# A change to a kernel

A Trainium2 kernel in raw Bass. Each change is traced through the code before it is run; then its result is given, and at the end why.

## The inputs

From the reference program:

~~~python
D_MODEL = 1024
BATCH = 1
SEQ = 256
DEPTH = 1
GRID_W = 64
N_DIFF_HEADS = 4
DIFF_HEAD_DIM = 64
DIFF_V_DIM = 2 * DIFF_HEAD_DIM
ROPE_THETA = 500000.0
ROPE_DIM = DIFF_HEAD_DIM // 4
Q_BLOCK = 128
N_NA_HEADS = 8
NA_HEAD_DIM = 64
NA_KR_MAX = 8
NA_KC = 16
A_QK_W = N_DIFF_HEADS * 2 * DIFF_HEAD_DIM
A_V_W = N_DIFF_HEADS * DIFF_V_DIM
B_W = N_NA_HEADS * NA_HEAD_DIM
IN_W = 2 * A_QK_W + A_V_W + 3 * B_W + 2 * D_MODEL
PEER_HEADS = 8
PEER_N_KEYS = 128
PEER_N_EXPERTS = PEER_N_KEYS * PEER_N_KEYS
PEER_QUERY_DIM = 256
PEER_TOPK = 16
PEER_TOKEN_BLOCK = 128
EPS = 1e-6
kernel_name = "hybrid_diffattn_natten_peer_block"
_drawn_inputs = setup_inputs
def setup_inputs(seed: int = 0) -> dict:
    key = jax.random.key(seed)
    ks = jax.random.split(key, 20)
    f32 = jnp.float32
    nrm = lambda k, shape, scale: jax.random.normal(k, shape, f32) * scale
    return {
        "x": nrm(ks[0], (BATCH, SEQ, D_MODEL), 1.0),
        "w_in": nrm(ks[1], (DEPTH, D_MODEL, IN_W), D_MODEL ** -0.5),
        "w_proj_a": nrm(ks[2], (DEPTH, A_V_W, D_MODEL), A_V_W ** -0.5),
        "w_proj_b": nrm(ks[3], (DEPTH, B_W, D_MODEL), B_W ** -0.5),
        "w_out": nrm(ks[4], (DEPTH, D_MODEL, D_MODEL), D_MODEL ** -0.5),
        "norm_mix": 1.0 + nrm(ks[5], (DEPTH, D_MODEL), 0.02),
        "norm_ffn": 1.0 + nrm(ks[6], (DEPTH, D_MODEL), 0.02),
        "norm_final": 1.0 + nrm(ks[7], (D_MODEL,), 0.02),
        "lambda_q1": nrm(ks[8], (DEPTH, DIFF_HEAD_DIM), 0.1),
        "lambda_k1": nrm(ks[9], (DEPTH, DIFF_HEAD_DIM), 0.1),
        "lambda_q2": nrm(ks[10], (DEPTH, DIFF_HEAD_DIM), 0.1),
        "lambda_k2": nrm(ks[11], (DEPTH, DIFF_HEAD_DIM), 0.1),
        "diff_subln": 1.0 + nrm(ks[12], (DEPTH, DIFF_V_DIM), 0.02),
        "na_rpb": nrm(ks[13], (DEPTH, N_NA_HEADS, 2 * NA_KR_MAX - 1, 2 * NA_KC - 1), 0.1),
        "peer_w_query": nrm(ks[14], (DEPTH, D_MODEL, PEER_HEADS * PEER_QUERY_DIM), D_MODEL ** -0.5),
        "peer_sub_keys": nrm(ks[15], (DEPTH, PEER_HEADS, 2, PEER_N_KEYS, PEER_QUERY_DIM // 2), (PEER_QUERY_DIM // 2) ** -0.5),
        "peer_u": nrm(ks[16], (DEPTH, PEER_N_EXPERTS, D_MODEL), D_MODEL ** -0.5),
        "peer_v": nrm(ks[17], (DEPTH, PEER_N_EXPERTS, D_MODEL), 0.5),
    }
def setup_inputs(seed=0):
    import zlib
    import numpy as np
    out = dict(_drawn_inputs(seed))
    spreads = {}
    factors = {'norm_final': 2.866, 'lambda_k1': 4.413, 'lambda_q2': 4.713}
    for name, (base, spread) in spreads.items():
        noise = np.random.default_rng([zlib.crc32(name.encode()), seed]).standard_normal(out[name].shape)
        drawn = base * np.exp(spread * noise) if base else spread * noise
        out[name] = __import__('jax').numpy.asarray(drawn.astype(out[name].dtype))
    for name, factor in factors.items():
        out[name] = (out[name] * factor).astype(out[name].dtype)
    return out
~~~

## The kernel

This version passes the check below. Parts that the changes do not touch are left out, as marked.

~~~python
from contextlib import ExitStack
import numpy as np
import concourse.bass as bass
from concourse import mybir
F32 = mybir.dt.float32
F32R = mybir.dt.float32r
U32 = mybir.dt.uint32
ALU = mybir.AluOpType
ACT = mybir.ActivationFunctionType
AX_X = mybir.AxisListType.X
P = 128
T = 256
TB = T // P
D = 1024
C = D // P
DH = 64
HA = 4
HB = 8
GRID_W, KC, KR_MAX = 64, 16, 8
ROWS = T // GRID_W
PH, NK, TOPK = 8, 128, 16
HP = PH * 2
EPS = 1e-6
LAM_INIT = 0.8 - 0.6 * float(np.exp(-0.0))
SCALE = DH ** -0.5
SINK = -3.0e38
MASKED = -1.0e30
T_QA, T_KA, T_VA = 0, HA, 2 * HA
T_QB = 3 * HA
T_KB, T_VB = T_QB + 4, T_QB + 8
T_GATE = T_QB + 12
T_PROJ = T_GATE + 16
T_OUT = T_PROJ + C
T_QUERY = T_OUT + C
T_U = T_QUERY + HP
NE_TILES = NK
T_V = T_U + NE_TILES
T_END = T_V + NE_TILES
RAW = 4
RING = 4
STORE_LAG = 5
LEAD = 3
UNROLL = 8
BY_BLOCK = 3
UNITS_A, UNITS_B = 8, 8
SLOT_A, SLOT_B = T_QB, T_GATE + 1
DVE_FRONT = (1, T_QUERY + 3)
ROPE_AT = {5: (0, 0), 6: (0, 1), 9: (1, 0), 10: (1, 1)}
BIAS_PARTS = 8
HALF_ROT = DH // 8
ROTATED = [(d + HALF_ROT) % (2 * HALF_ROT) if d < 2 * HALF_ROT else d for d in range(32)]
WARM = 12
N_COL = 2 * C + 1
WHOLE_LAG = 2
HALF = C // 2
RCOL_AT = 6
Y_AT = {T_GATE + 1: 0, T_GATE + 2: 1}
GTOK = 4
GSUB = 2
G_STEPS = (P - 16) // GTOK
G_FIRST = 41
G_LAST = G_FIRST + (G_STEPS - 1) // 3 * 8 + (G_STEPS - 1) % 3 * 3
ZERO_PARTS = 32
ZERO_COLS = NK * NK // ZERO_PARTS
HOTS = 4
DVE_LO = 16
EXP_AT = (11, 26)
TURN_AT = 39
LO_LEAD = 2
SCAN_LAG = 6
TINY = 1.0e-30
SHORT_X, SHORT_Y = 4, 4
N_CAND = SHORT_X * TOPK + (TOPK - SHORT_X) * SHORT_Y
APART = 16
NU = T - APART
GROUPS = 4
PER_GROUP = APART // GROUPS
DOTS_U = 12
RANKS_U = DOTS_U // GROUPS
DOT_TILES_U = (49, 55, 65, 68, 79, 84, 92, 97, 105, 111, 119, 124)
XROW_AT = 6
U_BUFS, V_BUFS = 4, 4
DOT_TILES = (10, 22, 38, 50)
DOT_GROUPS = (4, 7, 11, 14)
GELU_GROUPS = (2, 16)
SHARE_GROUPS = (3, 17)
ROW_TILES = (2, 9, 16, 23, 33, 39, 45, 51, 57, 63, 69, 75, 81, 87, 93, 99)
ROUND_TILES = (32, 56, 80, 104)
H_GROUP = 15
TAKE_GROUP = 28
PICK_TILE = 120
WIDE = 4
def dot_at(i):
    return DOT_TILES_U.index(i) if i in DOT_TILES_U else None
def row_token(m):
    return m % GROUPS * PER_GROUP + m // GROUPS
def g_step_at(i):
    at = i - G_FIRST
    if at < 0 or at % 8 not in (0, 3, 6):
        return None
    k = at // 8 * 3 + at % 8 // 3
    return k if k < G_STEPS else None
CONST = {}
_at = 0
for _name, _n in (("ident", P), ("cos", T), ("sin", T), ("iota16", 16), ("mask", GRID_W), ("part", 1)):
    CONST[_name] = (_at, _at + _n)
    _at += _n
N_CONST = _at
def unit_slot(n):
    return SLOT_A + n if n < UNITS_A else SLOT_B + n - UNITS_A
def units_at(slot, lag):
    return [n for n in range(UNITS_A + UNITS_B) if unit_slot(n) + lag == slot]
def token_pair(t):
    return T_VA <= t < T_QB or T_VB <= t < T_GATE
def bank_of(t):
    return (t // 2) % 2 if token_pair(t) else t % 2
def last_use(t):
    return max((x for x in range(t) if bank_of(x) == bank_of(t)), default=None)
def evac_engine(t):
    dve = lambda x: T_QB <= x < T_VB or T_GATE <= x < T_QUERY
    same = [x for x in range(t + 1) if dve(x) == dve(t)]
    return dve(t), len(same)
def act_takings(t):
    return sum(not evac_engine(x)[0] for x in range(t))
def build(nc, stream, urows, vrows, const, keys, bias, lamv, gfin, h1_dram, x_dram, a_dram, g_dram, out):
    with ExitStack() as top:
        def psum(name, shape):
            return top.enter_context(nc.psum_tensor(name, shape, F32))
        def sem(name):
            return top.enter_context(nc.semaphore(name))
        def sbs(stack, name, shape, dt=F32):
            return stack.enter_context(nc.sbuf_tensor(name, shape, dt))
# ... lines 133 to 137 left out
        with ExitStack() as front:
# ... lines 139 to 143 left out
            ones = sbs(front, "ones", [P, P])
            nmx = sbs(front, "nmx", [P, 16, 2])
            zs = sbs(front, "zs", [P, 16, 2])
            rz = sbs(front, "rz", [P, 16, 2])
# ... lines 148 to 150 left out
            with ExitStack() as mixer:
                qkT = sbs(mixer, "qkT", [P, 16, T])
                gates = sbs(mixer, "gates", [P, 16, T])
                vtok = sbs(mixer, "vtok", [P, TB, 8, P])
                biasm = sbs(mixer, "biasm", [P, TB, HB, T])
                prob = sbs(mixer, "prob", [P, 2, 2, T])
                dif = sbs(mixer, "dif", [P, 2, T])
                probT = sbs(mixer, "probT", [P, 2, 2 * T])
# ... lines 159 to 189 left out
        G = sbs(top, "G", [P, NU - P, NK])
# ... lines 191 to 195 left out
        def piece(at, n):
            return held[:, at:at + n, :].rearrange("p a b -> p (a b)")
# ... lines 198 to 235 left out
        nothing = hot1[:, 0, 0, :]
# ... lines 237 to 242 left out
        def K(name):
            a, b = CONST[name]
            return cst[:, a:b]
        ident = K("ident")
        pO = [psum("pO0", [P, 512]), psum("pO1", [P, 512])]
        pSS = psum("pSS", [P, 2, 512])
        pS = [pSS[:, 0, :], pSS[:, 1, :]]
        pTT = psum("pTT", [P, 2, 512])
        pT = [pTT[:, 0, :], pTT[:, 1, :]]
        pG = [pSS, pTT]
        pM = [psum("pM0", [P, 512]), psum("pM1", [P, 512])]
        banks = [pT[0], pT[1], pM[0][:], pM[1][:], pO[0][:], pO[1][:]]
        wide = [banks[c][:, 0:2 * NU].rearrange("p (q n) -> p q n", q=2) for c in range(WIDE)]
        acc = [banks[c][:, NU:NU + T] for c in range(WIDE)] + [banks[WIDE + (c - WIDE) // 2][:, c % 2 * T:(c % 2 + 1) * T] for c in range(WIDE, C)]
        end7 = pM[1][:, 0:NU]
        ends = [[pSS[:, q, :] for q in range(2)], [pTT[:, q, :] for q in range(2)]]
        sums = [pO[0][:, 0:1], pM[0][:, 0:1]]
        raw_landed = [sem(f"raw_landed{s}") for s in range(RAW)]
# ... lines 261 to 294 left out
        scores_done = sem("scores_done")
        scores_taken = sem("scores_taken")
        max_ready = sem("max_ready")
        exp_done = sem("exp_done")
# ... lines 299 to 371 left out
            def load_x(q):
                at = slice(N_COL + 2 * q * T if q else 0, N_COL + (2 * q + 2) * T)
                sp.dma_start(xcol[:, at], const["xcol"][:, at]).then_inc(x_landed[q], 16)
# ... lines 375 to 384 left out
            def load(t, s, row):
                sp.wait_ge(lo_ready, t - RAW + 1)
                sp.dma_start(raw[s][:], row).then_inc(raw_landed[s], 16)
# ... lines 388 to 408 left out
            def store(i, s2):
                sp.wait_ge(evac_act, i + (act_takings(T_U) + 1))
                sp.dma_start(a_dram[i] if isinstance(i, int) else a_dram[bass.ds(i, 1)], ast[s2][:, 0:NU]).then_inc(a_stored[s2], 16)
            def load_xrow(j):
                if j >= 4:
                    sp.wait_ge(dots_done, j - 3)
                sp.dma_start(xrow[j % 4], x_dram[row_token(j):row_token(j) + 1, :].to_broadcast([P, D])).then_inc(xrow_landed[j % 4], 16)
# ... lines 416 to 436 left out
            def load_v(i, s):
                row = vrows[i] if isinstance(i, int) else vrows[bass.ds(i, 1)]
                sp.wait_ge(lo_ready, i + (T_V - RAW + 1))
                sp.dma_start(raw[s][:], row).then_inc(raw_landed[s], 16)
            def load_a(i, s):
                sp.wait_ge(w_ready, i - 3)
                sp.dma_start(aring[s], a_dram[bass.ds(i, 1)] if not isinstance(i, int) else a_dram[i]).then_inc(a_landed[s], 16)
                sp.dma_start(gring[s], g_tiles[bass.ds(i, 1)] if not isinstance(i, int) else g_tiles[i]).then_inc(g_landed[s], 16)
# ... lines 445 to 453 left out
            def groups(first, end):
                with sp.Fori(first, end) as g:
                    for s in range(RAW):
                        load_v(g * RAW + s, s)
                        load_a(g * RAW + s, s)
# ... lines 459 to 480 left out
            def low(t, s):
                pool.wait_ge(hi_ready, t)
                pool.tensor_tensor(wlo[s], raw[s][:], whi[s].bitcast(F32), ALU.subtract).then_inc(lo_ready, 1)
# ... lines 484 to 486 left out
            def gather_u(j):
                if j >= U_BUFS:
                    pool.wait_ge(dots_done, j - U_BUFS + 1)
                s = row_token(j)
                pool.indirect_dma_start(urow[j % U_BUFS], None, urows, bass.IndirectOffsetOnAxis(uoff[:, s:s + 1], 0)).then_inc(urow_landed[j % U_BUFS], 16)
            def gather_v(m):
                r = m // GROUPS
                if r:
                    pool.wait_ge(rounds_done, r)
                s = row_token(m)
                pool.indirect_dma_start(urow[U_BUFS + m % V_BUFS], None, picked, bass.IndirectOffsetOnAxis(uoff[:, s:s + 1], 0)).then_inc(urow_landed[U_BUFS + m % V_BUFS], 16)
# ... lines 498 to 527 left out
        def _(act):
            def hi(t, s, turn):
                act.wait_ge(raw_landed[s], turn * 16)
                if not (isinstance(t, int) and t < RING):
                    act.wait_ge(tile_done, t - RING + 1)
                act.activation(whi[s], raw[s][:], ACT.Copy).then_inc(hi_ready, 1)
            def landings(t):
                return t // RAW + 1
            def hi_at(t):
                if t < T_END:
                    hi(t, t % RING, landings(t))
            def gained_hi(gain0, c):
                act.activation((yhi if gain0 else xhi)[:, c, :], xT[:, c, :], ACT.Copy, scale=col[:, gain0 + c:gain0 + c + 1]).then_inc(gain_hi, 1)
            def rms_root(k):
                act.wait_ge(meansq, k)
                act.activation(rstd[:], rstd[:], ACT.Sqrt).then_inc(root, 1)
            def normed_hi(c):
                act.wait_ge(normed, c + 1)
                act.activation(xhi[:, c, :], gates[:, c, :], ACT.Copy).then_inc(norm_hi, 1)
            def tanh_gate(j):
                act.wait_ge(evac_dve, evac_engine(T_GATE + j)[1])
                act.activation(gates[:, j, :], gates[:, j, :], ACT.Tanh, scale=0.5).then_inc(gated, 1)
            for q in range(2):
                at = slice(N_COL + 2 * q * T if q else 0, N_COL + (2 * q + 2) * T)
                act.dma_start(xcol[:, at], const["xcol"][:, at]).then_inc(x_landed[q], 16)
            act.preload_act_table(ACT.Sqrt)
# ... lines 554 to 556 left out
            def raw_copy(k):
                act.wait_ge(tile_done, k + 1)
                act.activation(qkT[:, k, :], pO[k % 2][:, 0:T], ACT.Copy, scale=SCALE if k < HA else 1.0).then_inc(evac_act, 1)
            for half in range(2):
                part = slice(half * HALF, (half + 1) * HALF)
                act.wait_ge(raw_landed[1], 16)
                act.activation(whi[1][:, part], raw[1][:, part], ACT.Copy).then_inc(hi_ready if half else second_hi, 1)
# ... lines 564 to 567 left out
            for k in range(T_PROJ):
# ... lines 569 to 572 left out
                if k < T_VA:
                    if k == 3:
                        rms_root(1)
                        act.wait_ge(lam_sums, 1)
                        act.activation(lam[:, 2:4], lam[:, 0:2], ACT.Exp).then_inc(lam_exps, 1)
                elif token_pair(k) and k % 2:
                    act.wait_ge(tile_done, k + 1)
                    if k == T_VA + 1:
                        act.wait_ge(rcol_ready, 1)
                    v = k - 1 - T_VA if k < T_QB else k - 1 - T_VB + HA
                    for b in range(TB):
                        last = act.activation(vtok[:, b, v:v + 2, :], pO[bank_of(k)][:, b * 2 * P:(b + 1) * 2 * P].rearrange("p (v n) -> p v n", v=2),
                                              ACT.Copy, scale=rcol[:, b:b + 1])
                    last.then_inc(evac_act, 2)
                if k > T_GATE:
                    tanh_gate(k - 1 - T_GATE)
                for n in units_at(k - 1, 3):
                    if n < UNITS_A:
                        act.wait_ge(pv_done, n + 1)
                        act.activation(gates[:, n // 2, n % 2 * P:(n % 2 + 1) * P], pM[n % 2][:, 0:P], ACT.Square, accum_out=ssA[:, 1, n:n + 1])
                        act.activation(oA[:, n // HA, n % HA, :], pM[n % 2][:, 0:P], ACT.Copy).then_inc(pv_taken, 1)
                    else:
                        act.wait_ge(pv_done, n + 1)
                        act.activation(yhi[:, HA + (n - UNITS_A) % HA, (n - UNITS_A) // HA * P:((n - UNITS_A) // HA + 1) * P], pM[n % 2][:, 0:P], ACT.Copy).then_inc(yb_hi, 1)
                for n in units_at(k, 1):
                    if n >= UNITS_A:
                        act.wait_ge(inverse_ready, n - UNITS_A + 1)
                        for m in range(2):
                            act.activation(prob[:, n % 2, m, :], prob[:, n % 2, m, :], ACT.Copy, scale=rz[:, n, m:m + 1]).then_inc(prob_normed, 1)
                for n in units_at(k, 0):
                    act.wait_ge(max_ready, n + 1)
                    if n >= 2:
                        if n - 2 < UNITS_A:
                            act.wait_ge(dif_ready, n - 1)
                        else:
                            act.wait_ge(probs_turned, n - 1)
                    for m in range(2):
                        src = pS[m][:, 0:T] if n < UNITS_A else prob[:, n % 2, m, :]
                        act.activation(prob[:, n % 2, m, :], src, ACT.Exp, bias=nmx[:, n, m:m + 1],
                                       accum_out=zs[:, n, m:m + 1]).then_inc(exp_done, 1)
                if k == T_GATE - 1:
                    act.wait_ge(ya_meansq, 1)
                    act.activation(ssA[:, 0, :], ssA[:, 0, :], ACT.Sqrt).then_inc(ya_root, 1)
                if k in Y_AT:
                    j = Y_AT[k]
                    act.wait_ge(y_full, j + 1)
                    act.activation(yhi[:, 0:HA, j * P:(j + 1) * P], yf[:], ACT.Copy).then_inc(y_hi, 1)
            for k in range(T_PROJ, T_QUERY):
                hi_at(k + LEAD)
                if k == T_PROJ:
                    tanh_gate(2 * C - 1)
                if k < T_OUT:
                    j = k - T_PROJ
                    act.wait_ge(m_full, j + 1)
                    act.activation(mhi[:, j, :], mfull[:, j % 2, :], ACT.Copy).then_inc(m_hi, 1)
                elif k == T_OUT:
                    act.preload_act_table(ACT.Sqrt)
                if k >= T_OUT:
                    act.wait_ge(evac_dve, evac_engine(k)[1])
                    gained_hi(C, k - T_OUT)
                    act.activation(gates[:, k - T_OUT, :], xT[:, k - T_OUT, :], ACT.Square).then_inc(squares, 1)
            def take_scores(hp):
                act.wait_ge(key_scores, hp + 1)
                if hp == 0:
                    act.wait_ge(rcol_ready, 2)
                for b in range(TB):
                    last = act.activation(sc[:, b, hp, :], pS[hp % 2][:, b * NK:(b + 1) * NK], ACT.Copy, scale=rcol[:, b:b + 1])
                last.then_inc(sbank_taken, 1)
            for k in range(T_QUERY, T_U):
# ... lines 642 to 656 left out
            def gelu(i):
                act.wait_ge(tile_done, T_U + i + 1)
                if i >= 2:
                    act.wait_ge(a_stored[i % 2], 16 * (i // 2))
                act.activation(ast[i % 2][:, 0:NU], pO[i % 2][:, 0:NU], ACT.Gelu).then_inc(evac_act, 1)
            def low_hots(u):
                act.wait_ge(hots_ready, u + 1)
                last = None
                for tok in range(GSUB):
                    at = u * GSUB + tok
                    last = act.activation(ghots[u % HOTS][:, tok, 1, :], ghots[u % HOTS][:, tok, 0, :].bitcast(F32), ACT.Copy,
                                          scale=routeT[:, 2, at:at + 1])
                last.then_inc(low_hots_ready, 1)
# ... lines 670 to 693 left out
            def w_hi(i, s):
                act.wait_ge(w_ready, i + 1)
                act.wait_ge(tile_done, i + (T_V - RING + 1))
                act.activation(ghi[s % RING], wfull[s % 2], ACT.Copy).then_inc(ghi_ready, 1)
# ... lines 698 to 703 left out
            def groups(first, end):
                with act.Fori(first, end) as g:
                    for s in range(4):
                        hi(g * 4 + (s + T_V + LEAD), (s + LEAD) % RING, g + landings(T_V + s + LEAD))
                        w_hi(g * 4 + (s + 2), s + 2)
            def gelu_dots(part):
                act.wait_ge(dots_done, APART if part else DOTS_U)
                at = slice(DOTS_U, APART) if part else slice(0, DOTS_U)
                act.activation(dots[:, at], dots[:, at], ACT.Gelu).then_inc(dots_gelu, 1)
            groups(1, GELU_GROUPS[0])
# ... lines 714 to 717 left out
            act.wait_ge(rounds_done, PER_GROUP)
            act.activation(ysum.rearrange("p (b n) -> p b n", b=2), pSS[:], ACT.Copy).then_inc(ysum_ready, 1)
            groups(TAKE_GROUP, NE_TILES // 4 - 1)
            for i in range(NE_TILES - 4, NE_TILES - 2):
# ... lines 722 to 724 left out
            def gained(c):
                return act.activation(hg[:, c, :], hT[:, c, :], ACT.Copy, scale=gfc[:, c:c + 1])
# ... lines 727 to 748 left out
        def _(dve):
            order = [0]
            def mark(ins):
                order[0] += 1
                ins.then_inc(dve_order, 1)
                return order[0]
            def link(ins):
                dve.wait_ge(dve_order, mark(ins))
            def low_w(t):
                dve.wait_ge(hi_ready, t)
                dve.tensor_tensor(wlo[t % RING], raw[t % RING][:], whi[t % RING].bitcast(F32), ALU.subtract).then_inc(lo_ready, 1)
            def low_front(t):
                if DVE_FRONT[0] <= t < DVE_FRONT[1]:
                    low_w(t)
            def gained_low(gain0, c):
                done = (C if gain0 else 0) + c + 1
                dve.wait_ge(gain_hi, done)
                hi, lo = (yhi, ylo) if gain0 else (xhi, xlo)
                dve.scalar_tensor_tensor(lo[:, c, :], xT[:, c, :], col[:, gain0 + c:gain0 + c + 1], hi[:, c, :].bitcast(F32),
                                         ALU.mult, ALU.subtract).then_inc(gain_lo, 1)
            def rms(k):
                dve.wait_ge(ssq_done, k)
                dve.tensor_scalar(rstd[:], (pS[1] if k == 1 else pM[0])[:, 0:T], 1.0 / D, EPS, ALU.mult, ALU.add).then_inc(meansq, 1)
                dve.wait_ge(root, k)
                dve.reciprocal(rstd[:], rstd[:]).then_inc(rstd_ready, 1)
                dve.wait_ge(rstd_ready, k)
            def normed_full(gain0, c):
                dve.scalar_tensor_tensor(gates[:, c, :], xT[:, c, :], col[:, gain0 + c:gain0 + c + 1], rstd[:],
                                         ALU.mult, ALU.mult).then_inc(normed, 1)
            def normed_low(c):
                dve.wait_ge(normed, c + 1)
                dve.wait_ge(norm_hi, c + 1)
                dve.tensor_tensor(xlo[:, c, :], gates[:, c, :], xhi[:, c, :].bitcast(F32), ALU.subtract).then_inc(norm_lo, 1)
            for half in range(2):
                dve.wait_ge(raw_landed[0] if half else head_landed, 16)
                part = slice(half * HALF, (half + 1) * HALF)
                dve.tensor_copy(whi[0][:, part], raw[0][:, part]).then_inc(head_hi, 1)
                dve.wait_ge(head_hi, half + 1)
# ... lines 787 to 799 left out
            def lambda_sums():
                dve.wait_ge(const_landed, 16 * 3)
                for m in range(2):
                    link(dve.tensor_tensor(mtmp[:, m, 0:DH], rtmp[:, m, 0:DH], rtmp[:, m, DH:2 * DH], ALU.mult))
                dve.tensor_reduce(lam[:, 0:2], mtmp[:, :, 0:DH], AX_X, ALU.add).then_inc(lam_sums, 1)
            def lambda_rest():
                dve.wait_ge(lam_exps, 1)
                link(dve.tensor_tensor(lam[:, 4:5], lam[:, 3:4], lam[:, 2:3], ALU.subtract))
                link(dve.tensor_scalar(lam[:, 5:6], lam[:, 4:5], -LAM_INIT, None, ALU.add))
                link(dve.tensor_scalar(lam[:, 6:7], col[:, 2 * C:2 * C + 1], 1.0 - LAM_INIT, None, ALU.mult))
            def take_turned(n):
                if n >= 2:
                    dve.wait_ge(pv_done, n - 1)
                dve.wait_ge(probs_turned, n + 1)
                w = T if n < UNITS_A else 2 * T
                dve.tensor_copy(probT[:, n % 2, 0:w], pT[n % 2][:, 0:w]).then_inc(turned_taken, 1)
            def pair_low(n):
                u = n - UNITS_A
                dve.wait_ge(yb_hi, u + 1)
                at = (slice(None), HA + u % HA, slice(u // HA * P, (u // HA + 1) * P))
                dve.tensor_tensor(ylo[at], pM[n % 2][:, 0:P], yhi[at].bitcast(F32), ALU.subtract).then_inc(yb_lo, 1)
            def y_parts(j, t):
                dve.wait_ge(y_turned, j + 1)
                if j:
                    dve.wait_ge(y_lo, j)
                dve.tensor_scalar(yf[:], pT[j % 2].rearrange("p (h t) -> p h t", h=HA), lam[:, 6:7], None, ALU.mult).then_inc(y_full, 1)
                low_front(t)
                dve.wait_ge(y_full, j + 1)
                dve.wait_ge(y_hi, j + 1)
                at = (slice(None), slice(0, HA), slice(j * P, (j + 1) * P))
                dve.tensor_tensor(ylo[at], yf[:], yhi[at].bitcast(F32), ALU.subtract).then_inc(y_lo, 1)
            bview = biasm[:].rearrange("p b h (r c) -> p b (h r) c", c=GRID_W)
            tables = mfull
            def rope(half, part):
                raws = qkT[:, half * HA:(half + 1) * HA, :]
                turned = oB[:].rearrange("p b h v -> p (b h v)")
                turned3 = turned.rearrange("p (h t) -> p h t", t=T)
# ... lines 837 to 845 left out
            for k in range(T_PROJ + 1):
                if k in ROPE_AT and ROPE_AT[k][0]:
                    rope(*ROPE_AT[k])
                if 0 < k < T_QB:
# ... lines 850 to 858 left out
                if k == RCOL_AT:
                    dve.wait_ge(rstd_turned, 1)
                    dve.tensor_copy(rcol[:], pTT[:, :, 0:1].rearrange("p b o -> p (b o)")).then_inc(rcol_ready, 1)
                if k in ROPE_AT and not ROPE_AT[k][0]:
                    rope(*ROPE_AT[k])
                if T_QB <= k < T_VB or T_GATE <= k < T_PROJ:
                    dve.wait_ge(tile_done, k + 1)
                    taken = qkT[:, k - T_QB + 8, :] if k < T_VB else gates[:, k - T_GATE, :]
                    dve.tensor_tensor(taken, pO[k % 2][:, 0:T], rstd[:], ALU.mult).then_inc(evac_dve, 1)
                for n in units_at(k - 1, 3):
                    if n >= UNITS_A:
                        pair_low(n)
                for n in units_at(k, 1):
                    dve.wait_ge(exp_done, 2 * (n + 1))
                    if n < UNITS_A:
                        link(dve.reciprocal(rz[:, n, :], zs[:, n, :]))
                        if n >= 2:
                            dve.wait_ge(probs_turned, n - 1)
                        link(dve.tensor_scalar(rtmp[:, 0, :], prob[:, n % 2, 1, :], rz[:, n, 1:2], lam[:, 5:6], ALU.mult, ALU.mult))
                        dve.scalar_tensor_tensor(dif[:, n % 2, :], prob[:, n % 2, 0, :], rz[:, n, 0:1], rtmp[:, 0, :],
                                                 ALU.mult, ALU.add).then_inc(dif_ready, 1)
                        dve.wait_ge(dif_ready, n + 1)
                    else:
                        dve.reciprocal(rz[:, n, :], zs[:, n, :]).then_inc(inverse_ready, 1)
                for n in units_at(k, 0):
                    dve.wait_ge(scores_done, n + 1)
                    if n < UNITS_A:
                        dve.tensor_reduce(nmx[:, n, :], pSS[:, :, 0:T], AX_X, ALU.max, negate=True).then_inc(max_ready, 1)
                    else:
                        h, b = (n - UNITS_A) % HA, (n - UNITS_A) // HA
                        if n == UNITS_A:
                            dve.wait_ge(bias_masked, TB * ROWS)
                        if n - 2 >= UNITS_A:
                            dve.wait_ge(probs_turned, n - 1)
                        dve.scalar_tensor_tensor(prob[:, n % 2, :, :], pSS[:, :, 0:T], SCALE,
                                                 biasm[:, b, 2 * h:2 * h + 2, :], ALU.mult, ALU.add).then_inc(scores_taken, 1)
                        dve.wait_ge(scores_taken, n - UNITS_A + 1)
                        dve.tensor_reduce(nmx[:, n, :], prob[:, n % 2, :, :], AX_X, ALU.max, negate=True).then_inc(max_ready, 1)
                for n in units_at(k, 2):
                    take_turned(n)
                if T_QB <= k < T_PROJ and k not in Y_AT:
                    low_front(k + LEAD)
                if T_VB <= k < T_GATE:
                    dve.wait_ge(bias_landed, 16 * BIAS_PARTS)
                    for part in (2 * (k - T_VB), 2 * (k - T_VB) + 1):
                        view = bview[:, part // ROWS, (part % ROWS) * HB:(part % ROWS + 1) * HB, :]
                        dve.tensor_tensor(view, view, K("mask").unsqueeze(1).to_broadcast([P, HB, GRID_W]), ALU.add).then_inc(bias_masked, 1)
                if k == T_GATE - 1:
                    dve.wait_ge(pv_taken, UNITS_A)
                    flat = oA[:].rearrange("p b h v -> p (b h) v")
                    dve.tensor_scalar(ssA[:, 0, :], ssA[:, 1, :], 1.0 / P, EPS, ALU.mult, ALU.add).then_inc(ya_meansq, 1)
                    dve.wait_ge(ya_root, 1)
                    link(dve.reciprocal(ssA[:, 1, :], ssA[:, 0, :]))
                    dve.tensor_tensor(flat, flat, ssA[:, 1, :].unsqueeze(2).to_broadcast([P, TB * HA, P]), ALU.mult).then_inc(y_ready, 1)
                if k in Y_AT:
                    y_parts(Y_AT[k], k + LEAD)
# ... lines 915 to 930 left out
            def add_square(c):
                dve.wait_ge(squares, c + 2)
                ins = dve.tensor_tensor(gates[:, 0, :], gates[:, 0, :], gates[:, c, :], ALU.add)
                if c == C - 2:
                    ins.then_inc(squares_added, 1)
                else:
                    link(ins)
# ... lines 938 to 947 left out
            def more_low(n):
                for _ in range(n):
                    low_w(at_lo[0])
                    at_lo[0] += 1
            def top16_both(vals, idx, src, work, lows=0):
                first = [mark(dve.max(vals[b][:, 0:8], src[b])) for b in range(TB)]
                left = []
                for b in range(TB):
                    dve.wait_ge(dve_order, first[b])
                    dve.max_index(idx[b][:, 0:8], vals[b][:, 0:8], src[b])
                    left.append(mark(dve.match_replace(work[b], vals[b][:, 0:8], src[b], SINK)))
                second = []
                if lows:
                    more_low(lows)
                for b in range(TB):
                    dve.wait_ge(dve_order, left[b])
                    second.append(mark(dve.max(vals[b][:, 8:16], work[b])))
                done = None
                for b in range(TB):
# ... lines 967 to 969 left out
            def best_keys(pairs, lows=0):
                dve.wait_ge(sbank_taken, max(hp for hp, _ in pairs) + 1)
                return top16_both([top_v[:, b, hp, :] for hp, b in pairs], [top_i[:, b, hp, :] for hp, b in pairs],
                                  [sc[:, b, hp, :] for hp, b in pairs], [scm[:, x, :] for x in range(len(pairs))], lows)
# ... lines 974 to 1004 left out
            for b in range(TB):
# ... lines 1006 to 1037 left out
                dve.wait_ge(dve_order, found)
                link(dve.scalar_tensor_tensor(pick_x[:, 0, b], pick_f[:, b], float(SHORT_X - split // SHORT_Y), places[:, 1], ALU.add, ALU.max))
                link(dve.tensor_scalar(places[:, 1], pick_x[:, 0, b], float(SHORT_Y), float(split - SHORT_X * SHORT_Y), ALU.mult, ALU.add))
                link(dve.scalar_tensor_tensor(pick_f[:, b], pick_x[:, 0, b], float(TOPK), places[:, 1], ALU.mult, ALU.min))
                link(dve.tensor_tensor(pick_x[:, 1, b], places[:, 0], pick_f[:, b], ALU.subtract))
                for q in range(2):
# ... lines 1044 to 1049 left out
                    dve.wait_ge(dve_order, found)
                    found = mark(dve.tensor_reduce(route[:, b, q].rearrange("p h k -> p (h k)"), eq[:], AX_X, ALU.add))
                    more_low(2 * b)
                    dve.wait_ge(dve_order, found)
# ... lines 1054 to 1057 left out
                dve.wait_ge(pick_exp, b + 1)
                link(dve.tensor_reduce(gsum[:, 0, b], route[:, b, 2], AX_X, ALU.add))
                link(dve.reciprocal(inverse, gsum[:, 0, b]))
                share = inverse.unsqueeze(2).to_broadcast([P, PH, TOPK])
# ... lines 1062 to 1078 left out
            def one_hots(u):
                if u >= HOTS:
                    dve.wait_ge(g_done, u - HOTS + 1)
                two = slice(u * GSUB, (u + 1) * GSUB)
                dve.tensor_tensor(hots[u % HOTS], routeT[:, 1, two].unsqueeze(2).to_broadcast([P, GSUB, P]),
                                  iota.unsqueeze(1).to_broadcast([P, GSUB, P]), ALU.is_equal)
                last = None
                for tok in range(GSUB):
                    at = slice(u * GSUB + tok, u * GSUB + tok + 1)
                    last = dve.tensor_scalar(ghots[u % HOTS][:, tok, 0, :], iota, routeT[:, 0, at], ghiT[:, at].bitcast(F32), ALU.is_equal, ALU.mult)
                last.then_inc(hots_ready, 1)
            def add_low(k):
                dve.wait_ge(g_copied, k + 1)
                at = G[:, k * GTOK:(k + 1) * GTOK, :]
                dve.tensor_tensor(at, pG[k % 2][:].rearrange("p b (t h i) -> p (b t) h i", t=GSUB, h=2)[:, :, 1], at, ALU.add).then_inc(gbanks_free, 1)
            def dot(j):
                dve.wait_ge(xrow_landed[j % 4], 16 * (j // 4 + 1))
                dve.wait_ge(urow_landed[j % U_BUFS], 16 * (j // U_BUFS + 1))
                dve.scalar_tensor_tensor(urow[j % U_BUFS], urow[j % U_BUFS], 1.0, xrow[j % 4], ALU.mult, ALU.mult, accum_out=dots[:, j:j + 1]).then_inc(dots_done, 1)
            def gates_apart(part):
                if part == 0:
                    link(dve.memset(shares, 0.0))
                dve.wait_ge(dots_gelu, part + 1)
                ranks = slice(RANKS_U, PER_GROUP) if part else slice(0, RANKS_U)
                dve.tensor_tensor(shares_at[:, :, ranks], share1.rearrange("p (j q) -> p j q", j=GROUPS)[:, :, ranks],
                                  dots.rearrange("p (q j) -> p j q", j=GROUPS)[:, :, ranks], ALU.mult).then_inc(shares_ready, 1)
            def weights(i, s, turn):
                mine = G[:, :, i:i + 1] if isinstance(i, int) else G[:, :, bass.ds(i, 1)]
                dve.wait_ge(a_landed[s], turn * 16)
                dve.tensor_tensor(wfull[s % 2][:, P:NU], aring[s][:, P:NU], mine.rearrange("p t o -> p (t o)"), ALU.mult)
                if isinstance(i, int) and i < RING:
                    dve.wait_ge(g_first[i], 16)
                else:
                    dve.wait_ge(g_landed[s], (turn - 1) * 16)
                dve.tensor_tensor(wfull[s % 2][:, 0:P], aring[s][:, 0:P], gring[s], ALU.mult).then_inc(w_ready, 1)
            def low(i, s):
                dve.wait_ge(w_ready, i + 1)
                dve.wait_ge(ghi_ready, i + 1)
                dve.tensor_tensor(glo[s % RING], wfull[s % 2], ghi[s % RING].bitcast(F32), ALU.subtract).then_inc(glo_ready, 1)
            def v_low(i, s):
                dve.wait_ge(hi_ready, i + T_V)
                dve.tensor_tensor(wlo[s], raw[s][:], whi[s].bitcast(F32), ALU.subtract).then_inc(lo_ready, 1)
            def next_parts(i, s, turn):
                dve.wait_ge(glo_ready, i + 1)
                if not isinstance(i, int) or i + 2 < NE_TILES:
                    weights(i + 2, (s + 2) % 4, turn)
                low(i + 1, s + 1)
                if not isinstance(i, int) or i + LEAD < NE_TILES:
                    v_low(i + LEAD, (s + LEAD) % RING)
# ... lines 1128 to 1155 left out
            def groups(first, end):
                with dve.Fori(first, end) as g:
                    for s in range(4):
                        next_parts(g * 4 + s, s, g + ((s + 2) // 4 + 1))
# ... lines 1160 to 1181 left out
            def fold(c, other):
                return dve.tensor_tensor(sq[:, c, :], sq[:, c, :], sq[:, other, :], ALU.add)
# ... lines 1184 to 1215 left out
        def _(pe):
            def split_product(dst, terms):
                last = None
                for c, (sh, sl, mh, ml) in enumerate(terms):
                    for q, (st, mv) in enumerate(((sh, mh), (sh, ml), (sl, mh))):
                        last = pe.matmul(dst, st, mv, start=(c == 0 and q == 0), stop=(c == len(terms) - 1 and q == 2))
                return last
            def tile_wait(t):
                pe.wait_ge(lo_ready, t + 1)
                if last_use(t) is not None:
                    by_dve, count = evac_engine(last_use(t))
                    pe.wait_ge(evac_dve if by_dve else evac_act, count)
            def tile(s, bank, mh, ml):
                return split_product(pO[bank][:, 0:T], [(whi[s][:, c, :], wlo[s][:, c, :], mh[:, c, :], ml[:, c, :]) for c in range(C)])
# ... lines 1230 to 1238 left out
                    if c < C:
                        pe.wait_ge(high[0], high[1] + c + 1)
                        pe.matmul(dst, whi[s][:, c, :], mh[:, c, :], start=c == 0, stop=False)
                        pe.matmul(dst, wlo[s][:, c, :], mh[:, c, :], start=False, stop=False)
                    e = c - WHOLE_LAG
                    if e >= 0:
                        pe.wait_ge(low[0], low[1] + e + 1)
                        last = pe.matmul(dst, whi[s][:, e, :], ml[:, e, :], start=False, stop=e == C - 1)
                return last
            def token_tiles(s, bank, b):
                tok = slice(b * P, (b + 1) * P)
                return split_product(pO[bank][:, b * 2 * P:(b + 1) * 2 * P],
                                     [(xhi[:, c, tok], xlo[:, c, tok], whis[:, s:s + 2, c, :], wlos[:, s:s + 2, c, :]) for c in range(C)])
            def square_sum(bank, k):
                pe.wait_ge(squares_added, k)
                ins = pe.matmul(bank[:, 0:T], ones[:], gates[:, 0, :], start=True, stop=k == 1)
                if k == 2:
                    pe.wait_ge(squares, C + 1)
                    ins = pe.matmul(bank[:, 0:T], ones[:], gates[:, C - 1, :], start=False, stop=True)
                ins.then_inc(ssq_done, 1)
            def scores(n):
                if 1 <= n <= UNITS_A:
                    pe.wait_ge(exp_done, 2 * n)
                elif n > UNITS_A:
                    pe.wait_ge(scores_taken, n - UNITS_A)
                last = None
                u = n if n < UNITS_A else n - UNITS_A
                h, b = u % HA, u // HA
                q0, k0 = (0, HA) if n < UNITS_A else (8, 12)
                if n == 0:
                    pe.wait_ge(roped, 2)
                if n == UNITS_A:
                    pe.wait_ge(evac_dve, evac_engine(T_VB - 1)[1])
                    pe.wait_ge(evac_act, evac_engine(T_GATE - 1)[1])
                for m in range(2):
                    rows = slice(m * DH, (m + 1) * DH)
                    last = pe.matmul(pS[m][:, 0:T], qkT[rows, q0 + h, b * P:(b + 1) * P], qkT[rows, k0 + h, :],
                                     start=True, stop=True)
                last.then_inc(scores_done, 1)
            def turn(n):
                if n >= 2:
                    pe.wait_ge(turned_taken, n - 1)
                last = None
                if n < UNITS_A:
                    pe.wait_ge(dif_ready, n + 1)
                    for kb in range(TB):
                        last = pe.transpose(pT[n % 2][:, kb * P:(kb + 1) * P], dif[:, n % 2, kb * P:(kb + 1) * P], ident)
                else:
                    pe.wait_ge(prob_normed, 2 * (n - UNITS_A + 1))
                    if n < UNITS_A + 2:
                        pe.wait_ge(y_full, 2)
                    for m in range(2):
                        for kb in range(TB):
                            last = pe.transpose(pT[n % 2][:, m * T + kb * P:m * T + (kb + 1) * P], prob[:, n % 2, m, kb * P:(kb + 1) * P], ident)
                last.then_inc(probs_turned, 1)
            def times_v(n):
                pe.wait_ge(turned_taken, n + 1)
                if 2 <= n < UNITS_A + 2:
                    pe.wait_ge(pv_taken, n - 1)
                elif n >= 2:
                    pe.wait_ge(yb_lo, n - 1 - UNITS_A)
                last = None
# ... lines 1301 to 1313 left out
            def turn_y(j):
                if j == 0:
                    pe.wait_ge(y_ready, 1)
                    pe.wait_ge(turned_taken, UNITS_A)
                last = None
                for h in range(HA):
                    last = pe.transpose(pT[j][:, h * P:(h + 1) * P], oA[:, j, h, :], ident)
                last.then_inc(y_turned, 1)
            def two_tiles():
                dst = [pO[t][:, 0:T] for t in range(2)]
                def high(t, c):
                    return pe.matmul(dst[t], whi[t][:, c, :], xhi[:, c, :], start=c == 0, stop=False)
                def low(t, c, stop=False):
                    return pe.matmul(dst[t], wlo[t][:, c, :], xhi[:, c, :], start=False, stop=stop)
                def rest(t, c, stop=False):
                    pe.wait_ge(gain_lo, c + 1)
                    return pe.matmul(dst[t], whi[t][:, c, :], xlo[:, c, :], start=False, stop=stop)
# ... lines 1331 to 1347 left out
                for c in range(C):
                    if c == 0:
                        pe.wait_ge(second_hi, 1)
                    elif c == HALF:
                        pe.wait_ge(hi_ready, 1)
                    high(1, c)
# ... lines 1354 to 1363 left out
            for _ in range(WARM):
                pe.matmul(pM[1][:, 0:P], ones[:], ones[:], start=True, stop=True)
            for k in range(T_PROJ):
                if k < 2:
                    if k == 0:
                        two_tiles()
                elif token_pair(k):
                    if k % 2 == 0:
                        tile_wait(k)
# ... lines 1373 to 1379 left out
                if k == 3:
                    square_sum(pS[1], 1)
                    pe.wait_ge(const_landed, 16 * 3)
                if k == RCOL_AT:
# ... lines 1384 to 1411 left out
            def score_keys(hp):
                if hp == 0:
                    pe.wait_ge(keys_landed, 16)
                if hp >= 2:
                    pe.wait_ge(sbank_taken, hp - 1)
                pe.wait_ge(evac_act, evac_engine(T_QUERY + hp)[1])
                last = None
                for b in range(TB):
                    last = pe.matmul(pS[hp % 2][:, b * NK:(b + 1) * NK], qp[:, hp, b * P:(b + 1) * P], keysT[:, hp, :], start=True, stop=True)
                last.then_inc(key_scores, 1)
            for k in range(T_QUERY, T_U):
# ... lines 1423 to 1443 left out
            def g_tokens(k, p):
                u = k * 2 + p
                pe.wait_ge(hots_ready, u + 1)
                pe.wait_ge(low_hots_ready, u + 1)
                last = None
                for tok in range(GSUB):
                    last = pe.matmul(pG[k % 2][:, p, tok * 2 * P:(tok + 1) * 2 * P], hots[u % HOTS][:, tok, :],
                                     ghots[u % HOTS][:, tok].rearrange("p h i -> p (h i)"), start=True, stop=True)
                last.then_inc(g_done, 1)
            def turn_route(b):
                last = None
                for a in range(3):
                    last = pe.transpose(pM[b][:, a * P:(a + 1) * P], route[:, b, a].rearrange("p h k -> p (h k)"), ident)
                last.then_inc(route_turned, 1)
# ... lines 1458 to 1485 left out
            def v_products(i, s, c, closing=False, dst=None, opening=False):
                last = None
                if c < WIDE:
                    pe.matmul(wide[c], whi[s][:, c, :], gpair[s], start=False, stop=False)
                    return pe.matmul(acc[c][:, 0:NU], wlo[s][:, c, :], ghi[s], start=False, stop=closing)
                for n, (st, mv) in enumerate(((whi, ghi), (whi, glo), (wlo, ghi))):
                    last = pe.matmul((acc[c] if dst is None else dst)[:, 0:NU], st[s][:, c, :], mv[s], start=opening and n == 0, stop=closing and n == 2)
                return last
            def v_wait(i):
                pe.wait_ge(lo_ready, i + (T_V + 1))
                pe.wait_ge(glo_ready, i + 1)
            def v_tile(i, s):
                v_wait(i)
                last = None
                for c in range(C):
                    last = v_products(i, s, c)
                last.then_inc(tile_done, 1)
            def rows_round(r):
                pe.wait_ge(shares_ready, 1 if r < RANKS_U else 2)
                last = None
                for half in range(2):
                    for j in range(GROUPS):
                        m = r * GROUPS + j
                        if half == 0:
                            pe.wait_ge(urow_landed[U_BUFS + m % V_BUFS], 16 * (r + 1))
                        part = slice(j * (P // GROUPS), (j + 1) * (P // GROUPS))
                        last = pe.matmul(pSS[part, half, :], shares[:, row_token(m), :], urow[U_BUFS + m % V_BUFS][:, half * 512:(half + 1) * 512],
                                         start=r == 0, stop=r == PER_GROUP - 1)
                last.then_inc(rounds_done, 1)
# ... lines 1515 to 1541 left out
            def turn_out(c, b):
                return pe.transpose(ends[b][c // 4][:, c % 4 * P:(c % 4 + 1) * P], hg[:, c, b * P:(b + 1) * P], ident2)
            def square_sums(n, c):
                for b in range(TB):
                    last = pe.matmul(sums[b], sq[:, c, b * P:(b + 1) * P], again[:], start=n == 0, stop=n == 3)
                    if n == 3:
                        last.then_inc(fin_sum, 1)
# ... lines 1549 to 1570 left out
    def put(name, a):
        c[:, CONST[name][0]:CONST[name][1]] = a
# ... lines 1573 to 1593 left out
def kernel(x, w_in, w_proj_a, w_proj_b, w_out, norm_mix, norm_ffn, norm_final,
# ... lines 1595 to 1598 left out
    def tiles(w):
        w = np.asarray(w)
        return w.reshape(C, P, -1, P).transpose(2, 1, 0, 3)
# ... lines 1602 to 1618 left out
    for name, a in (("stream", stream), ("vrows", vrows), ("xcol", xcol), ("consts", constants()), ("count", count),
# ... lines 1620 to 1622 left out
        aps[name] = nc.dram_tensor(f"in_{name}", a.shape, mybir.dt.from_np(a.dtype), kind="ExternalInput").ap()
    h1_dram = nc.dram_tensor("h1_scratch", (P, C, T), F32).ap()
    x_dram = nc.dram_tensor("x_scratch", (APART, D), F32).ap()
    a_dram = nc.dram_tensor("a_scratch", (NE_TILES, P, NU), F32).ap()
    g_dram = nc.dram_tensor("g_scratch", (NK * NK * P, 1), F32).ap()
    out = nc.dram_tensor("out_0", (P, TB, D), F32, kind="ExternalOutput").ap()
# ... lines 1629 to 1634 left out
~~~

## The check

Each version is built for the chip and then run in the instruction-level simulator with its race detector on. The run must end, and the outputs must be finite and agree with the reference within bounds. A version can fail by a data race, a semaphore race, a deadlock, NaN or inf, wrong values, a read of memory that it has not written, or a refusal by the build. The simulator fills memory that was never written with NaN and refuses most reads of bytes that still belong to an earlier tile.

## Change 1, to the kernel above

~~~diff
--- before.py
+++ after.py
@@ -107,7 +107,9 @@
     _at += _n
 N_CONST = _at
 def unit_slot(n):
-    return SLOT_A + n if n < UNITS_A else SLOT_B + n - UNITS_A
+    return SLOT_A + (n | 1) if n < UNITS_A else SLOT_B + (n - UNITS_A | 1)
+def unit_columns(n):
+    return slice(n % 2 * T, (n % 2 + 1) * T)
 def units_at(slot, lag):
     return [n for n in range(UNITS_A + UNITS_B) if unit_slot(n) + lag == slot]
 def token_pair(t):
@@ -607,7 +609,7 @@
                         else:
                             act.wait_ge(probs_turned, n - 1)
                     for m in range(2):
-                        src = pS[m][:, 0:T] if n < UNITS_A else prob[:, n % 2, m, :]
+                        src = pS[m][:, unit_columns(n)] if n < UNITS_A else prob[:, n % 2, m, :]
                         act.activation(prob[:, n % 2, m, :], src, ACT.Exp, bias=nmx[:, n, m:m + 1],
                                        accum_out=zs[:, n, m:m + 1]).then_inc(exp_done, 1)
                 if k == T_GATE - 1:
@@ -881,16 +883,16 @@
                     else:
                         dve.reciprocal(rz[:, n, :], zs[:, n, :]).then_inc(inverse_ready, 1)
                 for n in units_at(k, 0):
-                    dve.wait_ge(scores_done, n + 1)
+                    dve.wait_ge(scores_done, (n | 1) + 1)
                     if n < UNITS_A:
-                        dve.tensor_reduce(nmx[:, n, :], pSS[:, :, 0:T], AX_X, ALU.max, negate=True).then_inc(max_ready, 1)
+                        dve.tensor_reduce(nmx[:, n, :], pSS[:, :, unit_columns(n)], AX_X, ALU.max, negate=True).then_inc(max_ready, 1)
                     else:
                         h, b = (n - UNITS_A) % HA, (n - UNITS_A) // HA
                         if n == UNITS_A:
                             dve.wait_ge(bias_masked, TB * ROWS)
                         if n - 2 >= UNITS_A:
                             dve.wait_ge(probs_turned, n - 1)
-                        dve.scalar_tensor_tensor(prob[:, n % 2, :, :], pSS[:, :, 0:T], SCALE,
+                        dve.scalar_tensor_tensor(prob[:, n % 2, :, :], pSS[:, :, unit_columns(n)], SCALE,
                                                  biasm[:, b, 2 * h:2 * h + 2, :], ALU.mult, ALU.add).then_inc(scores_taken, 1)
                         dve.wait_ge(scores_taken, n - UNITS_A + 1)
                         dve.tensor_reduce(nmx[:, n, :], prob[:, n % 2, :, :], AX_X, ALU.max, negate=True).then_inc(max_ready, 1)
@@ -1257,9 +1259,9 @@
                     ins = pe.matmul(bank[:, 0:T], ones[:], gates[:, C - 1, :], start=False, stop=True)
                 ins.then_inc(ssq_done, 1)
             def scores(n):
-                if 1 <= n <= UNITS_A:
+                if n % 2 == 0 and 2 <= n <= UNITS_A:
                     pe.wait_ge(exp_done, 2 * n)
-                elif n > UNITS_A:
+                elif n % 2 == 0 and n > UNITS_A:
                     pe.wait_ge(scores_taken, n - UNITS_A)
                 last = None
                 u = n if n < UNITS_A else n - UNITS_A
@@ -1272,7 +1274,7 @@
                     pe.wait_ge(evac_act, evac_engine(T_GATE - 1)[1])
                 for m in range(2):
                     rows = slice(m * DH, (m + 1) * DH)
-                    last = pe.matmul(pS[m][:, 0:T], qkT[rows, q0 + h, b * P:(b + 1) * P], qkT[rows, k0 + h, :],
+                    last = pe.matmul(pS[m][:, unit_columns(n)], qkT[rows, q0 + h, b * P:(b + 1) * P], qkT[rows, k0 + h, :],
                                      start=True, stop=True)
                 last.then_inc(scores_done, 1)
             def turn(n):
~~~

### Trace

1. The diff, in order.
- `unit_slot`: units now share slots in pairs. `unit_columns(n)` is new: columns 0:256 or 256:512.
- ACT exp: for A units the source is `pS[m][:, unit_columns(n)]`.
- DVE: the wait on `scores_done` becomes `(n | 1) + 1`; the `tensor_reduce` and `scalar_tensor_tensor` read `pSS[:, :, unit_columns(n)]`.
- PE `scores`: the waits on `exp_done` and `scores_taken` stay for even n only.
- PE `scores`: the matmul destination becomes `pS[m][:, unit_columns(n)]`.

2. Slots. T_QB = 12, T_VB = 20, T_GATE = 24, T_PROJ = 40. In Python `n - UNITS_A | 1` is `(n - 8) | 1`. A units fall at 13,13,15,15,17,17,19,19; B units at 26,26,28,28,30,30,32,32. The last A slot stays 19 and the last B slot stays 32, so lag 3 with `k - 1` reaches 23 and 36. Both are inside the loops. Units n and n-2 remain two slots apart, as they were.

3. Shapes. `pSS` is `[P, 2, 512]` fp32, so each `pS[m]` is one 2 KiB bank. Columns 256:512 stay inside it. `pSS[:, :, 256:512]` is `[P, 2, 256]`, the shape of `prob[:, n % 2, :, :]`. The operands are legal, and no name is read without having been written: `scores(n)` writes the same columns that unit n later reads.

4. Does the start flag of `scores(1)` damage unit 0? The Trainium skill's PSUM page says that the first-matmul flag clears status bits over the bank and not data. Each score is a single matmul with `start=True, stop=True`, so nothing later accumulates on unit 0. The row halves m = 0 and m = 1 go to different banks, so two row tiles never share a bank. The values survive.

5. PE writes against readers. At slot 13, DVE waits `scores_done` 2 for n = 0 and for n = 1, so both score units have landed before either reduction. `scores(2)` waits `exp_done` 4: both exps of units 0 and 1 are over, and their starts needed `max_ready` 1 and 2, so the DVE reads are over too. `scores(3)` has no wait of its own but follows `scores(2)` on the in-order queue. At the middle trip, `scores(8)` waits `exp_done` 16, after all A units. For B, `scores(10)` waits `scores_taken` 2, which covers units 8 and 9. Thus the dropped odd waits lose no ordering between PE and a reader.

6. Deadlock, A units. At slot 13 DVE does reductions 0 and 1 and ACT does exps 0 and 1. At slot 14 DVE makes `dif` 0 and 1, waiting `exp_done` 2 and 4. At slot 15 ACT's units 2 and 3 wait `dif_ready` 1 and 2, met at 14. At slot 16 DVE's units 2 and 3 wait `probs_turned` 1 and 2; `turn(0)` and `turn(1)` need only `dif_ready` 1 and 2. `turn(2)` needs `turned_taken` 1, which `take_turned(0)` gives at DVE slot 15. `take_turned(2)` at 17 needs `pv_done` 1, whose input was taken at 15. The exact PE call sites are left out, but no printed wait asks for something later in its own chain.

7. Deadlock, end of A and B units. Unit 7's product is taken by ACT at 23, where DVE waits `pv_taken` 8 for `ya_meansq`; that is the same slot as before. `turn(8)` needs `y_full` 2, made by DVE at slot 26, and unit 8 is not normalised before 27. DVE's unit 10 at 28 waits `probs_turned` 9; the chain is `inverse_ready` at 27, `prob_normed` at 27, then the turn. At 32, unit 14 waits `probs_turned` 13 in the same way. No cycle shows.

8. SBUF buffers. Within a pair `prob`, `dif` and `probT` use `n % 2`, so the two units hold different halves. `rtmp[:, 0, :]` is shared, but `dve.wait_ge(dif_ready, n + 1)` closes unit 0 before unit 1 rewrites it. The columns of `zs`, `nmx` and `rz` are separate. For B the stt of unit 10 overwrites `prob` half 0 only after `probs_turned` 9. The counters keep one producer order each, so a wait for `max_ready` n + 1 still identifies unit n.

9. What now runs beside an A exp? DVE's slot-13 stream contains, back to back:
`dve.tensor_reduce(nmx[:, n, :], pSS[:, :, unit_columns(n)], ...).then_inc(max_ready, 1)` for n = 0, then the same for n = 1, after a `scores_done` wait already met. ACT waits `max_ready` 1 for n = 0 and reads `pS[0][:, 0:256]`, then `pS[1][:, 0:256]`. The completion of reduction 0 releases both ACT's exp 0 and DVE's reduction 1.

10. Is there an edge between exp 0 and reduction 1? DVE waits for no `exp_done` before lag 1, at slot 14. ACT waits only `max_ready` 1 for exp 0; `max_ready` 2 is waited afterwards, for n = 1. So nothing orders ACT's read of columns 0:256 against DVE's read of columns 256:512 in banks `pSS[:, 0]` and `pSS[:, 1]`, over all four quadrants. The columns are disjoint, but the banks are the same.

11. Does that count when both are reads? The Trainium skill's PSUM page gives the rule per bank and quadrant, whatever the address, and states that a ScalarE read with a VectorE read raises the collision and mostly returns wrong data. Before the change, PE's `exp_done` wait in `scores(n)` held back unit n's scores, and so its reduction, until exp n-1 was over. That edge is gone inside each pair. The same exposure returns at slots 15, 17 and 19.

12. Do B units share it? ACT reads `prob` in SBUF there, so only PE and DVE touch `pSS`; step 5 orders them. The fault lies in A pairs alone.

13. Weighing. Slots, values, SBUF reuse and counters close; the hidden PE call sites leave a small doubt about deadlock. The one open access is reduction n+1 on DVE beside exp n on ACT in both score banks, first at slot 13. Both are released by the same event, so overlap is likely. Were read against read not treated as a conflict, the arithmetic would be right and the version would pass. By the bank rule, the forecast is a PSUM bank conflict.

Verdict before the run: it fails with a data race (chance of passing: 36 in 100).

### Result

The version failed with a data race.

~~~text
PsumBankConflict: PSUM bank conflict (core 0): Activation READ(pSS) and the earlier DVE READ(pSS) both use PSUM bank 2, partitions 0-31, and nothing orders them: the earlier instruction is DVE instruction #54 and engine Activation is only synchronized with DVE instructions through #53.
Prior Instruction I-4033 : DVE TensorReduce wait:S[scores_done]>=2 out=[dt.float32@nmx_set+2:[[32, 128], [1, 2]]] in=[dt.float32@pSS_set+256:[[1024, 128], [512, 2], [1, 256]]] op=AluOpType.max axis=AxisListType.X negate=True  update:S[max_ready]++1
Current Instruction I-2142 : ACT Activation wait:S[max_ready]>=1 out=[dt.float32@prob_set:[[1024, 128], [1, 256]], dt.float32@zs_set:[[32, 128], [1, 1]]] in=[dt.float32@pSS_set:[[1024, 128], [1, 256]], dt.float32@nmx_set:[[32, 128], [1, 1]], 1, 0] func=ActivationFunctionType.Exp  update:S[exp_done]++1
~~~

## Trying a fix

Steps 9 and 10 found this: ACT's exp 0, released at `max_ready` 1, reads columns 0:256 beside the DVE reduction of unit 1 at offset 256, DVE #54, while ACT is synchronized only through #53. Each exp of an A pair must wait for both reductions.

~~~diff
--- before.py
+++ after.py
@@ -603,5 +603,5 @@
                             act.activation(prob[:, n % 2, m, :], prob[:, n % 2, m, :], ACT.Copy, scale=rz[:, n, m:m + 1]).then_inc(prob_normed, 1)
                 for n in units_at(k, 0):
-                    act.wait_ge(max_ready, n + 1)
+                    act.wait_ge(max_ready, (n | 1 if n < UNITS_A else n) + 1)
                     if n >= 2:
                         if n - 2 < UNITS_A:
~~~

Exps 0 and 1 now both follow reduction 1, and likewise in the pairs at slots 15, 17 and 19. The next pair's reductions stay behind `scores_done`, hence behind `exp_done`. Reduction n+1 waits for no exp of its own pair, so the longer wait closes no cycle. B units keep their wait. The doubt left is a fault hidden behind the first, likely at the unprinted PE call sites. Chance of passing: 85 in 100.

The patched version passed the check.

The run confirms the cure in the simulator, not on a chip. The cure gives up the overlap of a pair's first exp with the second reduction, the conflicting reads. "Each exp of an A pair must wait for both reductions" is too strong: an `exp_done` wait of DVE before the odd reduction would also order the reads. The forecast's doubt about unprinted PE call sites did not materialise.

## Why change 1 failed

The rule that decides comes from the Trainium skill's PSUM page: engines are kept apart per bank and quadrant, reads included, whatever the columns. Before the change, the odd unit's `exp_done` wait in `scores` kept its reduction behind the even unit's exp. A chip is exposed too: the page measures such reads as raising `PSUM_COLLISION`, mostly with wrong data. Overlap is likely there; this version was not run on one.

The trace in hindsight. The forecast was right. Steps 9 and 10 decided it, and the message names the pair they predict, at the first A slot. The end of step 9, and step 13 with its "same event", are too strong: reduction 1 carries only the `scores_done` wait, as the message shows, so it follows reduction 0 in DVE's queue and is not released by its completion; the missing order is the same. The deadlock doubt in steps 6 and 13 rested on left-out PE call sites; the patched version, which differs only in the ACT wait, settles it for the simulator.

To carry over. When two units' results are held in one PSUM bank at the same time and a wait between them is dropped, check every pair of engines that read or write the same quadrant of that bank, even on disjoint columns, for an order that replaces the one the old wait gave; either direction will do where both only read.
